# A change to a kernel

A Trainium2 kernel in raw Bass. Each change is traced through the code before it is run; then its result is given, and at the end why.

## The inputs

From the reference program:

~~~python
D_MODEL = 1024
BATCH = 1
SEQ = 512
DEPTH = 1
GRID_W = 64
N_HEADS = 8
HEAD_DIM = 64
ATTN_WIDTH = N_HEADS * HEAD_DIM
CONV_WIDTH = D_MODEL // 2
CONV_K = 3
WIN_ROWS_MAX = 8
WIN_COLS = 16
Q_COL_BLOCK = 16
KEY_COL_SPAN = 32
D_FF = 4 * D_MODEL
EPS = 1e-6
NEG_INF = -1e30
PROJ_SPLITS = [ATTN_WIDTH, ATTN_WIDTH, ATTN_WIDTH, CONV_WIDTH, CONV_WIDTH, CONV_WIDTH, D_MODEL]
PROJ_WIDTH = 3 * ATTN_WIDTH + 3 * CONV_WIDTH + 2 * D_MODEL
DEPTH_2 = 2
N_A_LAYERS = DEPTH_2 // 2
N_B_LAYERS = DEPTH_2 - N_A_LAYERS
D_FF_2 = 2816
RMS_EPS = 1e-6
RWKV_HEAD = 64
RWKV_HEADS = D_MODEL // RWKV_HEAD
DECAY_LORA = 64
AAA_LORA = 64
GATE_LORA = 128
GN_EPS = 64e-5
ATT_HEAD = 64
Q_HEADS = D_MODEL // ATT_HEAD
KV_HEADS = 4
GROUP = Q_HEADS // KV_HEADS
WINDOW = 128
BLOCK = 128
KV_WIDTH = KV_HEADS * ATT_HEAD
MASK_VALUE = -1e30
_drawn_inputs = setup_inputs
def setup_inputs(seed=0):
    out = dict(first_inputs(seed))
    for name, value in second_inputs(seed + 1).items():
        if name != "x":
            out[name + "_2"] = value
    return out
def setup_inputs(seed=0):
    import zlib
    import numpy as np
    out = dict(_drawn_inputs(seed))
    spreads = {}
    factors = {'q_norm_g': 8.0,
     'k_norm_g': 8.0,
     'rwkv_w1_2': 8.0,
     'rwkv_w2_2': 8.0,
     'rwkv_gn_b_2': 3.492,
     'attn_b_q_2': 8.0}
    for name, (base, spread) in spreads.items():
        noise = np.random.default_rng([zlib.crc32(name.encode()), seed]).standard_normal(out[name].shape)
        drawn = base * np.exp(spread * noise) if base else spread * noise
        out[name] = __import__('jax').numpy.asarray(drawn.astype(out[name].dtype))
    for name, factor in factors.items():
        out[name] = (out[name] * factor).astype(out[name].dtype)
    return out
~~~

## The kernel

This version passes the check below. Parts that the changes do not touch are left out, as marked.

~~~python
from contextlib import ExitStack
import numpy as np
from concourse import mybir
from concourse.alu_op_type import AluOpType as ALU
F32 = mybir.dt.float32
F32R = mybir.dt.float32r
ACT = mybir.ActivationFunctionType
AX_X = mybir.AxisListType.X
P = 128
T = 512
D = 1024
NT = D // P
SLAB = 2048
EPS = 1e-6
GN_EPS = 64e-5
# ... lines 16 to 31 left out
FIRST = {}
_n = 0
for _name, _k in _PARTS:
    FIRST[_name] = _n
    _n += _k
SLABS = _n
# ... lines 38 to 43 left out
    VEC[_name] = _v
    _v += _k
NVEC = _v
# ... lines 47 to 53 stand in the diff
NCST = _c0
def constants():
    c = np.zeros((P, NCST), np.float32)
# ... lines 57 to 62 left out
    for j in range(8):
        c[i, CST["sel"] + 16 * j + 2 * j + i // 64] = 1
    c[:, CST["mean"]] = 1 / D
    r, k = (i % 64)[:, None], np.arange(64)[None, :]
# ... lines 67 to 72 stand in the diff
        c[:, CST[f"lev{n}"]:CST[f"lev{n}"] + 64] = -(((r // s) % 2 == 1) & (k // s == r // s - 1)).astype(np.float32)
    return c
def spread_rows():
# ... lines 76 to 98 left out
def build(nc, x_in, stream, vec_in, cst_in, spread_in, restart_in, bias_in, mask_in, swa_in,
          x_out):
    ctx = ExitStack()
    with ctx:
# ... lines 103 to 111 left out
        work = sb("work", [P, 24, T])
        scratch = sb("scratch", [P, 4, T])
# ... lines 114 to 123 left out
        act_hi = nc.alloc_sbuf_tensor_at("act_hi", [P, NT, T], F32R, offset=base)
        act_lo = nc.alloc_sbuf_tensor_at("act_lo", [P, NT, T], F32R, offset=base + 8 * T * 4)
        hid_hi = nc.alloc_sbuf_tensor_at("hid_hi", [P, NT, T], F32R, offset=base + 16 * T * 4)
        hid_lo = nc.alloc_sbuf_tensor_at("hid_lo", [P, NT, T], F32R, offset=base + 24 * T * 4)
        ps = ctx.enter_context(nc.psum_tensor("ps", [P, 8, 512], F32))
        spill = nc.dram_tensor("spill", [8, P, NT, T], F32).ap()
        R_, K_, V_, LW_, A_, G_, Y_, BON_ = range(8)
        S = {n: sem(n) for n in (
# ... lines 132 to 136 left out
            "qk_sq", "qk_sum", "qk_mean", "qk_root", "qk_recip", "qk_bcast", "qk_done",
            "at_s", "at_max", "at_exp", "at_p", "at_pt", "at_ptsb", "at_vblk", "at_vt", "at_vtok", "at_o", "at_osb", "vtok_mm", "vtok_out",
            "t_made", "mix_made", "mix_hi", "mix_lo", "lora_mm", "lora_lo", "lora_out", "lora_g_out", "spilled",
# ... lines 140 to 147 stand in the diff
        def c(name, a=0, n=None, p0=0, p1=P):
            n = n if n is not None else {"ident": 128, "ones": 128, "blk64": 128, "blk1": 128, "sel": 16}.get(name, 64)
            return cst[p0:p1, CST[name] + a:CST[name] + a + n]
        def vec(name, k=0):
            return vecs[:, VEC[name] + k:VEC[name] + k + 1]
# ... lines 153 to 156 left out
        yflat = ybuf[:].rearrange("p k t -> p (k t)")
        def qk_squares(j):
            return area[:, (16 if j < 4 else 20) + j, :]
        spread, rows16, restart = yflat[:, 0:1024], yflat[0:16, 1024:1536], yflat[:, 1536:2048]
        rows16b = scratch[0:16, 2, :]
# ... lines 162 to 188 left out
        made = 0
# ... lines 190 to 192 left out
        AFTER_POST = {"ffn0_post": "lora", "mixer0_post": "ffn1_in0", "ffn1_post": "kv", "ffn2_post": "q2",
# ... lines 194 to 199 left out
        made = 0
# ... lines 201 to 210 left out
        STEPS = (16, 32)
        aflat = area[:].rearrange("p k t -> p (k t)")
        v_tiles = area[:, 24:32, :]
# ... lines 214 to 219 stand in the diff
        def in_a(m):
            return scratch[:, 3, :] if m % 2 == 0 else work[:, 21, :]
        def rw(name, m):
            if name in BY_TILE:
                return area[:, BY_TILE[name] + 8 * (m % 2), :]
            if name == "v":
                return area[:, 22 + m % 2, :]
            if name == "XT":
                return area[:, 6 + m % 2, :]
            if name[:2] == "LY":
                return work[:, 16 + int(name[2]), :]
            return area[:, SHARED[name], :]
        def before_turns(tile, level):
            return tile.rearrange("p (a b s) -> p a b s", b=2, s=2 << level)[:, :, 0, :]
        def after_turns(tile, level):
# ... lines 235 to 250 stand in the diff
        for n in range(5):
            NEEDS[f"LX{n}"] = (f"LY{n}", f"LT{n - 1}" if n else "KabT")
            NEEDS[f"LT{n}"] = (f"LY{n}", f"LT{n - 1}" if n else "KabT")
            if n:
                NEEDS[f"LY{n}"] = (f"LX{n - 1}",)
        JOB, OUT, BANK, BANK_BEFORE = {}, {}, {}, {}
# ... lines 257 to 273 stand in the diff
            k = work[64 * h:64 * h + 64, 4 + t // 4, :].rearrange("p (r c) -> p r c", c=64)
            return [k[:, :, NA_KEY0[t % 4]:NA_KEY0[t % 4] + 32]]
        def swa_q(t, h):
# ... lines 277 to 286 left out
        def _(sp):
            sp.dma_start(vecs[:], vec_in).then_inc(S["vecs_loaded"], 16)
            sp.dma_start(w_raw[:, 0, :], stream[0]).then_inc(raw_loaded[0], 16)
            sp.dma_start(x[:, 0:4, :], x_in[:, 0:4, :]).then_inc(S["x_loaded"], 16)
            sp.dma_start(x[:, 4:8, :], x_in[:, 4:8, :]).then_inc(S["x2_loaded"], 16)
            sp.dma_start(w_raw[:, 1, :], stream[1]).then_inc(raw_loaded[1], 16)
            sp.dma_start(cst[:], cst_in).then_inc(S["consts_loaded"], 16)
            sp.dma_start(work[:, 12:24, :], bias_in).then_inc(S["bias_loaded"], 16)
            sp.dma_start(area[:, 24:26, :].rearrange("p k t -> p (k t)")[:, 0:768], mask_in).then_inc(S["bias_loaded"], 16)
            def raw(begin, end):
                with sp.Fori(begin, end) as i:
# ... lines 298 to 303 stand in the diff
                sp.dma_start(IN_LW, spill[LW_][:, m]).then_inc(S["lw_loaded"], 16)
                if m >= 2:
                    sp.wait_ge(S["prep_done"], m - 1)
                sp.dma_start(in_a(m), spill[A_][:, m]).then_inc(S["a_loaded"], 16)
                sp.wait_ge(S["rk_made"], m)
                sp.dma_start(IN_K, spill[K_][:, m]).then_inc(S["k_loaded"], 16)
                sp.dma_start(IN_R, spill[R_][:, m]).then_inc(S["r_loaded"], 16)
                if m >= 2:
# ... lines 312 to 319 stand in the diff
            tt = nc.gpsimd.tensor_tensor
            def lo(n, s):
                pool.wait_ge(S["hi_made"], n + 1)
                tt(w_lo[:, s, :], w_raw[:, s, :], w_hi[:, s, :].bitcast(F32), ALU.subtract).then_inc(S["lo_made"], 1)
            def split(first, end):
# ... lines 325 to 330 left out
            def lo_by_halves(n, count):
                pool.wait_ge(S["hi_half"], count)
# ... lines 333 to 337 left out
            def rwkv_pool():
                pool.wait_ge(S["v_spilled"], 64)
                for m in range(1, NT):
# ... lines 341 to 347 left out
                    if m >= 2:
                        pool.wait_ge(S["dve_jobs"], OUT["Q", m - 2][1])
# ... lines 350 to 353 left out
                    tt(rw("dg", m).rearrange("p (n t) -> p n t", t=CH), c("eye").unsqueeze(1).broadcast_to([P, NCH, 64]),
                       grown[:, :, 64:65].broadcast_to([P, NCH, 64]), ALU.mult)
                    pool.wait_ge(S["dve_jobs"], OUT["spread", m][1])
                    tt(b, kkc, in_a(m), ALU.mult)
                    tt(rw("KK", m).rearrange("p (n t) -> p n t", t=CH), kkc.rearrange("p (n t) -> p n t", t=CH), grown[:, :, 0:64],
# ... lines 359 to 364 stand in the diff
                end = FIRST[AFTER_POST[name]] + 1 if name in AFTER_POST else SLABS - 1
# ... lines 366 to 372 stand in the diff
                    lo(end, 1)
                if name in WEIGHTS_EARLY:
                    lo_by_halves(end, WEIGHTS_EARLY[name] + 1)
                    done = end + 1
                for k in range(0, NT, 2) if name in PRE_AFTER else range(NT if name in AFTER_POST else 5):
                    pool.wait_ge(S["t_scaled"], T_BEFORE[name] + (k // 2 if name in PRE_AFTER else k) + 1)
                    tt(x[:, k, :], x[:, k, :], work[:, k, :], ALU.add).then_inc(S["x_made"], 1)
        @block.tensor
        def _(pe):
            mm = nc.tensor.matmul
            def slab_start(first, i, s):
                pe.wait_ge(S["lo_made"], i * 2 + (first + s + 1))
                if first or not isinstance(i, int):
                    pe.wait_ge(banks_free[s], i + first // 2)
            def slab(first, i, s, hi, lo, kt=8, middle=None, early=None, half=None):
                slab_start(first, i, s)
                for m in range(2):
                    for k in range(kt):
                        inst = product(s, m, k, hi, lo, k == kt - 1)
                        if m == 0 and k == 1 and early is not None:
                            early()
                    if m == 0 and half is not None:
                        inst.then_inc(half, 1)
# ... lines 396 to 406 stand in the diff
                with pe.Fori(begin, count // 2) as i:
                    for s in range(2):
                        slab(first, i, s, hi, lo, kt=kt)
            def eager_slab(first, hi, lo, kt, wait_tile):
                slab_start(first, 0, 0)
                for k in range(kt):
                    wait_tile(k)
                    for m in range(2):
                        inst = product(0, m, k, hi, lo, k == kt - 1)
                inst.then_inc(S["slab_mm"], 1)
# ... lines 417 to 420 left out
            def eager_out(key, first, kt):
                def pair_made(k):
# ... lines 423 to 425 left out
                    elif k % 2 == 0:
                        pe.wait_ge(banks_free[1], (first - kt) // 2 + k // 2 + 1)
                eager_slab(first, hid_hi, hid_lo, kt, pair_made)
            def pre_slabs(name, first, count, hi=act_hi, lo=act_lo):
                eager_slab(first, hi, lo, NT, lambda k: pe.wait_ge(S["ulo_made"], NT * SPLIT_NO[name] + k + 1))
                if name == "first":
                    pe.wait_ge(S["consts_loaded"], 16)
# ... lines 433 to 440 stand in the diff
                        else:
                            slab(first, i, s, hi, lo, kt=kt, half=S["half_mm"] if i + s == 2 else None)
                pe.wait_ge(S["sq_added"], NORM[name] + 1)
                sum_of(name, 0, True, False)
                sum_of(name, 1, False, False)
                pe.wait_ge(S["sq_made"], 4 * NORM[name] + 4)
                sum_of(name, 7, False, True).then_inc(S["sum_mm"], 1)
                stay_warm(1)
                spread_rms(name)
                stay_warm(4)
# ... lines 451 to 453 left out
            def wide_slab(first, s, hi, lo, k0):
                slab_start(first, 0, s)
                for m in range(4):
                    for k in range(4):
                        a = k * 512 + m * 128
                        wh, wl = w_hi[:, s, a:a + 128], w_lo[:, s, a:a + 128]
# ... lines 460 to 476 left out
            def ffn(f):
                for cn, kt in enumerate(FFN_CHUNKS):
# ... lines 479 to 488 left out
                    else:
                        post_slabs(f"ffn{f}_post", first + kt, hid_hi, hid_lo, kt=kt,
                                   eager=lambda: eager_out(key, first + kt, kt))
# ... lines 492 to 547 left out
                return inst
            def rwkv_job(kind, m):
                chunk = lambda tile, n: tile[:, 64 * n:64 * n + 64]
# ... lines 551 to 559 stand in the diff
                    half = out[:, 32 * n:32 * n + 32]
                    if kind[:2] == "LY":
                        inst = by_head(half, chunk(rw("KabT", m), n), before_turns(chunk(rw("X", m), n), int(kind[2])))
# ... lines 563 to 567 left out
                    elif kind == "y":
                        if n:
                            inst = by_head(chunk(out, n), state_of(n), chunk(rw("Q", m), n))
# ... lines 571 to 587 stand in the diff
                    if kind == "KabT":
                        pe.wait_ge(S["prep_done"], m + 1)
                    if kind == "vT":
                        pe.wait_ge(S["v_loaded"], 16 * (m + 1))
# ... lines 592 to 600 stand in the diff
                for m in range(NT):
                    pe.wait_ge(S["kk_sq"], m + 1)
                    inst = mm(ps[0:16, 7, :], c("sel", 16 * m), work[:, m, :], start=(m == 0), stop=(m == NT - 1))
# ... lines 604 to 612 left out
            def qk_spread(j):
                if j >= 4:
                    pe.wait_ge(S["qk_done"], j - 3)
                mm(ps[:, 4 + j % 4, :], spread[0:16, 128 * j:128 * j + 128], rows16, start=True, stop=True).then_inc(S["qk_bcast"], 1)
# ... lines 617 to 657 left out
            for j, (col, hi, lo) in enumerate(((0, act_hi, act_lo), (0, hid_hi, hid_lo), (128, act_hi, act_lo))):
                for k in range(NT):
                    pe.wait_ge(S["mix_lo"], NT * j + k + 1)
                    a = k * 256 + col
                    wh, wl = w_hi[:, 0, a:a + 128], w_lo[:, 0, a:a + 128]
# ... lines 663 to 668 left out
            for j in range(24):
# ... lines 670 to 675 left out
                wh, wl = w_hi[:, 1, a:a + 128], w_lo[:, 1, a:a + 128]
# ... lines 677 to 680 left out
                inst.then_inc(S["lora_mm"] if j < 23 else S["slab_mm"], 1)
            pe.wait_ge(S["banks1_free"], FIRST["r"] // 2)
            for name, j, hi, lo in (("r", 3, act_hi, act_lo), ("k", 4, hid_hi, hid_lo), ("v", 5, act_hi, act_lo)):
                eager_slab(FIRST[name], hi, lo, NT, lambda k: pe.wait_ge(S["mix_lo"], NT * j + k + 1))
                slab(FIRST[name], 0, 1, hi, lo, middle=kk_sums if name == "v" else None)
                if name != "v":
                    slabs(FIRST[name], 4, hi, lo, begin=1)
            slab(FIRST["v"], 1, 0, act_hi, act_lo)
            slab(FIRST["v"], 1, 1, act_hi, act_lo, middle=lambda: rwkv_pe(0, 1))
# ... lines 690 to 713 stand in the diff
            pre_slabs("mixer1_pre", FIRST["q2"], 4)
            for b in range(4):
                for a in range(2):
# ... lines 717 to 722 left out
            post_slabs("mixer1_post", FIRST["o2"], act_hi, act_lo,
                       eager=lambda: eager_slab(FIRST["o2"], act_hi, act_lo, NT, lambda k: pe.wait_ge(S["branch_made"], k + 2)))
            ffn(3)
        @block.scalar
        def _(act):
            af = nc.scalar.activation
            def hi_next(first, i, s):
                act.wait_ge(raw_loaded[1 - s], (i + (first // 2 + s + 1 if s else first // 2 + 1)) * 16)
                if first + s or not isinstance(i, int):
                    act.wait_ge(S["slab_mm"], i * 2 + (first + s))
                nc.scalar.copy(w_hi[:, 1 - s, :], w_raw[:, 1 - s, :]).then_inc(S["hi_made"], 1)
            def slabs(first, count, body=None, head=None):
# ... lines 735 to 742 left out
                begin = 1 if head is not None else 0
                end = first + count == SLABS
# ... lines 745 to 769 left out
            def pre(name, free, x_ready):
                act.wait_ge(S["slab_mm"], free)
                for k in range(NT):
                    x_ready(k)
                    dst = hid_hi if name == "kv" else act_hi
                    af(dst[:, k, :], x[:, k, :], ACT.Copy, scale=vec(GAIN[name], k)).then_inc(S["uhi_made"], 1)
                    if k % 2:
                        square_of_x(name, k // 2)
            def second_hi():
                for k in range(NT):
                    af(act_hi[:, k, :], x[:, k, :], ACT.Copy, scale=vec(GAIN["ffn2_pre"], k)).then_inc(S["uhi2_made"], 1)
# ... lines 781 to 786 left out
                return ready
            def x_after_slabs(first):
                return lambda k: act.wait_ge(banks_free[k // 2 % 2], first // 2 + k // 4 + 1)
# ... lines 790 to 798 stand in the diff
                    af(pairs(squares(name))[:, n], pairs(ybuf)[:, n], ACT.Square).then_inc(S["sq_made"], 1)
                if first + 4 < SLABS:
                    hi_next(first, 1, 1)
                preload(ACT.Sqrt)
                act.wait_ge(S["half_out"], POST_NO[name] + 1)
                af(squares(name)[:, 6, :], ybuf[:, 6, 0:T], ACT.Square).then_inc(S["half_sq"], 1)
                n = first + 5
                if name in WEIGHTS_EARLY:
                    act.wait_ge(raw_loaded[1], (n // 2 + 1) * 16)
                    act.wait_ge(S["slab_mm"], n - 1)
                    nc.scalar.copy(w_hi[:, 1, 0:1024], w_raw[:, 1, 0:1024]).then_inc(S["hi_half"], 1)
                act.wait_ge(banks_free[1], first // 2 + 2)
                af(squares(name)[:, 7, :], ybuf[:, 7, 0:T], ACT.Square).then_inc(S["sq_made"], 1)
                if name in WEIGHTS_EARLY:
                    nc.scalar.copy(w_hi[:, 1, 1024:2048], w_raw[:, 1, 1024:2048]).then_inc(S["hi_made"], 1)
                root(name)
# ... lines 815 to 840 left out
            def attention(a):
                g0, steps = 16 * a, STEPS[a]
                for t in range(steps + 3):
# ... lines 844 to 850 left out
                    if t < steps:
                        g, b, e = g0 + t, t % 3, t % 2
                        act.wait_ge(S["at_max"], g + 1)
                        for h in range(2):
                            inst = af(p_buf[:, b, h, :], p_buf[:, b, h, :], ACT.Exp,
                                      bias=small[:, 12 + 2 * e + h:13 + 2 * e + h],
                                      accum_out=small[:, 16 + 2 * e + h:17 + 2 * e + h])
                        if a == 1:
                            for h in range(2):
                                inst = af(small[:, 24 + 2 * e + h:25 + 2 * e + h],
                                          sinks[:, 2 * (t // 4) + h:2 * (t // 4) + h + 1], ACT.Exp,
                                          bias=small[:, 12 + 2 * e + h:13 + 2 * e + h])
# ... lines 863 to 895 left out
            def rwkv_act():
# ... lines 897 to 937 left out
                for n in range(4):
# ... lines 939 to 943 left out
                    if n == 1:
                        act.wait_ge(S["spilled"], 80)
                        act.wait_ge(S["mix_lo"], 6 * NT)
                        act.dma_start(IN_LW, spill[LW_][:, 0]).then_inc(S["lw_loaded"], 16)
                        act.dma_start(in_a(0), spill[A_][:, 0]).then_inc(S["a_loaded"], 16)
                        act.dma_start(IN_K, spill[K_][:, 0]).then_inc(S["k_loaded"], 16)
                        act.dma_start(IN_R, spill[R_][:, 0]).then_inc(S["r_loaded"], 16)
                        act.wait_ge(S["v_spilled"], 16)
                        act.dma_start(rw("v", 0), spill[V_][:, 0]).then_inc(S["v_loaded"], 16)
                        act.wait_ge(S["kk_max"], 1)
                        af(rows16, rows16, ACT.Sqrt).then_inc(S["kk_root"], 1)
# ... lines 955 to 957 left out
                    act.wait_ge(S["slab_mm"], FIRST["v"] + n + 1)
                    nc.scalar.copy(pairs(v_tiles)[:, n], banks(2 * s)).then_inc(banks_free[s], 1)
                    act.wait_ge(banks_free[s], FIRST["v"] // 2 + i + 1)
# ... lines 961 to 981 stand in the diff
                    act.wait_ge(S["prep_done"], m)
                af(kkc, IN_K, ACT.Copy, scale=vec("k_k", m)).then_inc(S["kkc_made"], 1)
                act.wait_ge(S["a_loaded"], 16 * (m + 1))
                af(rw("K", m), in_a(m), ACT.Identity, scale=vec("k_a", m), bias=oma[:, m:m + 1]).then_inc(S["at_made"], 1)
            def decays(m):
                act.wait_ge(S["cum_made"], m + 1)
                af(grown[:, :, 1:65], cum.rearrange("p (n t) -> p n t", t=CH), ACT.Exp, scale=-DECAY).then_inc(S["grown_made"], 1)
                act.wait_ge(S["grown_made"], m + 1)
                af(cum, cum, ACT.Exp, scale=DECAY).then_inc(S["inv_made"], 1)
            def rwkv_act_jobs():
                for kind, m in ORDER:
                    if kind == "LY0":
                        act.wait_ge(S["job_mm"], JOB[kind, m])
                        af(rk_sums, c("blk1"), ACT.Copy, scale=vec("r_k", m)).then_inc(S["rkw_made"], 1)
                        if m + 1 < NT:
# ... lines 997 to 1002 stand in the diff
                    p = ps[:, BANK[kind, m], :]
                    if kind == "U":
                        inst = af(rw("U", m), p, ACT.Copy, scale=-1.0)
# ... lines 1006 to 1013 left out
            nc.scalar.copy(w_hi[:, 0, :], w_raw[:, 0, :]).then_inc(S["hi_made"], 1)
            for k in range(NT):
                if k % 4 == 0:
                    act.wait_ge(S["x2_loaded"] if k else S["x_loaded"], 16)
                af(act_hi[:, k, :], x[:, k, :], ACT.Copy, scale=vec(GAIN["first"], k)).then_inc(S["uhi_made"], 1)
# ... lines 1019 to 1091 left out
        def _(dve):
            tt = nc.vector.tensor_tensor
            stt = nc.vector.scalar_tensor_tensor
            ts = nc.vector.tensor_scalar
            copy = nc.vector.tensor_copy
# ... lines 1097 to 1120 left out
            def lo_of_x(name, k):
                dve.wait_ge(S["uhi_made"], NT * SPLIT_NO[name] + k + 1)
                hi, lo = (hid_hi, hid_lo) if name == "kv" else (act_hi, act_lo)
# ... lines 1124 to 1142 left out
            def post_slabs(name, first, body):
                for n in range(3):
                    dve.wait_ge(S["slab_mm"], first + n + 1)
                    body(slice(2 * n, 2 * n + 2), banks(2 * (n % 2))).then_inc(banks_free[n % 2], 1)
                    if n == 2:
                        add_squares(name, 1)
                dve.wait_ge(S["half_mm"], POST_NO[name] + 1)
                body(slice(6, 7), banks(2, 1)).then_inc(S["half_out"], 1)
                add_squares(name, 2)
                dve.drain()
                dve.wait_ge(S["half_sq"], POST_NO[name] + 1)
                sq = squares(name)
                tt(sq[:, 0, :], sq[:, 0, :], sq[:, 6, :], ALU.add).then_inc(S["sq_added"], 1)
                dve.wait_ge(S["slab_mm"], first + 4)
                body(slice(7, 8), banks(3, 1)).then_inc(banks_free[1], 1)
# ... lines 1158 to 1239 left out
            def rwkv_dve():
# ... lines 1241 to 1251 left out
                for j in range(6):
                    hi, lo = (hid_hi, hid_lo) if j in (1, 4) else (act_hi, act_lo)
# ... lines 1254 to 1264 left out
                    for k in range(NT + 1):
                        e = NT * j + k
                        if k < NT:
# ... lines 1268 to 1271 left out
                            stt(out=scratch[:, 2 + k % 2, :], in0=ybuf[:, k, 0:T], scalar=vec(f"mu{MIX[j]}", k), in1=scratch[:, k % 2, :],
                                op0=ALU.mult, op1=ALU.add).then_inc(S["mix_made"], 1)
                        if k:
                            dve.wait_ge(S["mix_hi"], e)
                            dve.wait_ge(S["mix_made"], e)
                            tt(lo[:, k - 1, :], scratch[:, 2 + (k - 1) % 2, :], hi[:, k - 1, :].bitcast(F32), ALU.subtract).then_inc(S["mix_lo"], 1)
                dve.wait_ge(S["slab_mm"], FIRST["v"])
# ... lines 1279 to 1284 left out
                ts(rows16, ps[0:16, 7, :], 1e-24, None, ALU.max).then_inc(S["kk_max"], 1)
                dve.wait_ge(S["kk_root"], 1)
# ... lines 1287 to 1313 stand in the diff
                return tile.rearrange("p (n t) -> p n t", t=CH)
            def mask(name):
                return c(name).unsqueeze(1).broadcast_to([P, NCH, 64])
            def scan(m):
                dve.wait_ge(S["lw_loaded"], 16 * (m + 1))
                if m:
                    dve.wait_ge(S["prep_done"], m)
                nc.vector.tensor_tensor_scan(cum, restart, IN_LW, 0.0, ALU.mult, ALU.add).then_inc(S["cum_made"], 1)
            def products_0():
# ... lines 1323 to 1333 left out
                dve.wait_ge(S["job_mm"], JOB["spread", 0])
                tt(kkc, kkc, ps[:, BANK["spread", 0], :], ALU.mult).then_inc(S["dve_jobs"], 1)
                dve.drain()
                tt(b, kkc, in_a(0), ALU.mult)
                tt(chunks(rw("KK", 0)), chunks(kkc), grown[:, :, 0:64], ALU.mult)
                dve.drain()
                tt(b, b, cum, ALU.mult).then_inc(S["prep_done"], 1)
# ... lines 1341 to 1349 stand in the diff
                        inst.then_inc(S["dve_jobs"], 1)
                        continue
# ... lines 1352 to 1358 stand in the diff
                        tt(chunks(rw("KabT", m)), chunks(p), mask("strict"), ALU.mult)
                        dve.drain()
                        inst = tt(chunks(rw("XT", m)), chunks(rw("XT", m)), mask("eye"), ALU.add)
# ... lines 1362 to 1542 left out
def stream_of(a):
    out = np.zeros((SLABS, P, SLAB), np.float32)
    def put(name, w, width=256, tiles=None):
        kt = w.shape[0] // P
# ... lines 1547 to 1590 left out
def kernel(**inputs):
# ... lines 1592 to 1596 left out
    bias = np.stack([rpb[:, rel_r, rel_c[:, n, :]] for n in range(3)], 2).transpose(1, 0, 2, 3)
# ... lines 1598 to 1612 left out
~~~

## The check

Each version is built for the chip and then run in the instruction-level simulator with its race detector on. The run must end, and the outputs must be finite and agree with the reference within bounds. A version can fail by a data race, a semaphore race, a deadlock, NaN or inf, wrong values, a read of memory that it has not written, or a refusal by the build. The simulator fills memory that was never written with NaN and refuses most reads of bytes that still belong to an earlier tile. The race detector takes semaphore waits and drains, with what follows from them, as order. Queue order serves between TensorE's matmuls and transposes, except in the row-tile case below; on another engine it does not order a compute instruction's write after an earlier compute instruction's read, whatever the distance. It also counts as data races, when nothing orders them, two engines on one PSUM bank and 32-partition quadrant, reads included; two matmuls from different row tiles of one tiling mode into one bank and quadrant; and two Pool instructions in which different Q7 cores both read or both write the same 16 partitions, the cores being counted from each operand's start partition. A wait on an engine's compute instruction covers its earlier compute instructions. Most reads of SBUF or PSUM bytes last written under another tensor's name are refused, padding included.

## Change 1, to the kernel above

~~~diff
--- before.py
+++ after.py
@@ -47,7 +47,7 @@
 CST = {}
 _c0 = 0
 for _name, _k in [("ident", 128), ("ones", 128), ("blk64", 128), ("blk1", 128), ("sel", 128), ("mean", 1),
-                  ("strict", 64), ("incl", 64), ("eye", 64), ("firstT", 64), ("first", 64),
+                  ("strict", 64), ("incl", 64), ("eye", 64), ("cen", 64), ("firstT", 64), ("first", 64),
                   ("lev0", 64), ("lev1", 64), ("lev2", 64), ("lev3", 64), ("lev4", 64), ("sinks", 16)]:
     CST[_name] = _c0
     _c0 += _k
@@ -67,6 +67,7 @@
     c[:, CST["strict"]:CST["strict"] + 64] = r < k
     c[:, CST["incl"]:CST["incl"] + 64] = r <= k
     c[:, CST["eye"]:CST["eye"] + 64] = r == k
+    c[:, CST["cen"]:CST["cen"] + 64] = (r == k) - 1 / 64
     c[:, CST["firstT"]:CST["firstT"] + 64] = -((k % 2 == 1) & (r == k - 1)).astype(np.float32)
     c[:, CST["first"]:CST["first"] + 64] = -((r % 2 == 1) & (k == r - 1)).astype(np.float32)
     for n, s in enumerate((2, 4, 8, 16, 32)):
@@ -140,8 +141,7 @@
             "v_spilled", "lw_loaded", "a_loaded", "r_loaded", "k_loaded", "v_loaded", "kk_sq", "kk_sum", "kk_max", "kk_root", "kk_recip",
             "cum_made", "kkc_made", "at_made", "grown_made", "inv_made", "rkw_made", "rk_made", "prep_done",
             "job_mm", "dve_jobs", "act_jobs", "pe_waited",
-            "gn_loaded", "gn_mean", "gn_d", "gn_sq", "gn_sum", "gn_var", "gn_root", "gn_recip", "gn_bcast", "gn_scaled", "gn_affine",
-            "gn_gated", "gn_hi", "gn_lo",
+            "g_loaded", "g7_loaded", "gn_sq", "gn_root", "gn_affine", "gn_recip", "gn_gated", "gn_hi", "gn_lo",
         )}
         raw_loaded = (S["raw0_loaded"], S["raw1_loaded"])
         banks_free = (S["banks0_free"], S["banks1_free"])
@@ -214,6 +214,10 @@
         IN_LW, IN_K, IN_R = scratch[:, 0, :], scratch[:, 1, :], scratch[:, 2, :]
         cum, grown = yflat[:, 2048:2560], yflat[:, 2560:3080].rearrange("p (n t) -> p n t", t=65)
         kkc, rk_sums = yflat[:, 3080:3592], yflat[:, 3592:3720]
+        gn_var, gn_root, gn_rstd = yflat[:, 3720:3728], yflat[:, 3728:3736], yflat[:, 3736:3744]
+        gn_square = work[:, 23, :]
+        def gate(m):
+            return work[:, 22 if m < NT - 1 else 21, :]
         BY_TILE = {"R": 16, "KK": 17, "b": 18, "K": 19, "rk": 20, "dg": 21}
         SHARED = {"KabT": 0, "KakT": 1, "Kv": 2, "RkT": 3, "RbT": 4, "X": 5, "kT": 8, "bT": 9, "vT": 10, "KKT": 11,
                   "W": 12, "U": 13, "M": 14, "Q": 15, "C": 30, "S": 31}
@@ -235,16 +239,23 @@
             return tile.rearrange("p (a b s) -> p a b s", b=2, s=2 << level)[:, :, 1, :]
         def state_of(n):
             return rw("C", 0)[:, 0:64] if n == 1 else rw("S", 0)[:, 64 * n:64 * n + 64]
-        ROUND = [("W", -1), ("U", -1), ("LY0", 0), ("M", -1), ("C", -1), ("LX0", 0), ("LT0", 0), ("S1", -1), ("Q", -1), ("kT", 0),
-                 ("LY1", 0), ("S2", -1), ("Yo", -1), ("KakT", 0), ("LX1", 0), ("LT1", 0), ("S3", -1), ("bT", 0), ("RkT", 0),
-                 ("LY2", 0), ("S4", -1), ("vT", 0), ("RbT", 0), ("spread", 1), ("LX2", 0), ("LT2", 0), ("S5", -1), ("KKT", 0),
-                 ("LY3", 0), ("S6", -1), ("Kv", 0), ("LX3", 0), ("LT3", 0), ("y", -1), ("bonus", 0), ("LY4", 0),
-                 ("KabT", 1), ("X", 1), ("LT4", 0)]
+        ROUND = [("W", -1), ("U", -1), ("LY0", 0), ("gs", -2), ("M", -1), ("C", -1), ("LX0", 0), ("LT0", 0), ("gq", -2), ("S1", -1),
+                 ("Q", -1), ("kT", 0), ("LY1", 0), ("S2", -1), ("gr", -2), ("Yo", -1), ("KakT", 0), ("LX1", 0), ("LT1", 0), ("S3", -1),
+                 ("gx", -2), ("bT", 0), ("RkT", 0), ("LY2", 0), ("S4", -1), ("vT", 0), ("RbT", 0), ("spread", 1), ("LX2", 0), ("LT2", 0),
+                 ("S5", -1), ("KKT", 0), ("LY3", 0), ("S6", -1), ("Kv", 0), ("LX3", 0), ("LT3", 0), ("y", -1), ("LY4", 0),
+                 ("KabT", 1), ("LT4", 0), ("bonus", 0), ("X", 1)]
+        LAST = [("W", 7), ("U", 7), ("split", 1), ("gs", 6), ("out", 1), ("M", 7), ("C", 7), ("gq", 6), ("split", 2), ("out", 2), ("S1", 7),
+                ("Q", 7), ("split", 3), ("gr", 6), ("S2", 7), ("Yo", 7), ("S3", 7), ("gx", 6), ("out", 3), ("S4", 7), ("split", 4),
+                ("out", 4), ("S5", 7), ("split", 0), ("out", 0), ("S6", 7), ("split", 5), ("out", 5), ("y", 7), ("split", 6), ("out", 6),
+                ("gs", 7), ("gq", 7), ("gr", 7), ("gx", 7), ("split", 7)]
+        SPLITS = [tile for kind, tile in LAST if kind == "split"]
         ORDER = [("spread", 0), ("KabT", 0), ("X", 0)]
-        for m in range(NT + 1):
+        for m in range(NT):
             ORDER += [(kind, m + late) for kind, late in ROUND if 0 <= m + late < NT]
+        ORDER += LAST
+        NO_JOB = ("gq", "gr", "split", "out")
         BY_ACT = ("kT", "bT", "vT", "KKT", "Kv", "W", "U", "C", "Yo")
-        NEEDS = {"W": ("LT4", "KKT"), "U": ("LT4", "Kv"), "M": ("W", "bT"), "C": ("U", "kT", "vT", "bT"), "Q": ("W", "RbT"),
+        NEEDS = {"W": ("LT4", "KKT"), "U": ("LT4", "Kv"), "M": ("W", "bT"), "C": ("U", "kT", "vT", "bT"), "Q": ("W", "RbT"), "gs": ("y",),
                  "Yo": ("U", "vT", "RkT", "RbT"), "Kv": ("KakT", "vT"), "S1": ("M", "C"), "y": ("S6", "Q"), "LY0": ("KabT", "X")}
         for n in range(2, 7):
             NEEDS[f"S{n}"] = (f"S{n - 1}",)
@@ -257,17 +268,28 @@
         counts = {"dve_jobs": 0, "act_jobs": 0}
         in_bank = {}
         turn = 4
-        for n, job in enumerate(ORDER):
+        jobs = 0
+        last_turn = False
+        for job in ORDER:
+            if job == LAST[0]:
+                last_turn = True
+            if job[0] in NO_JOB:
+                continue
             engine = "act_jobs" if job[0] in BY_ACT else "dve_jobs"
             counts[engine] += 1
-            JOB[job], OUT[job] = n + 1, (engine, counts[engine])
-            if job[0][0] == "S":
+            jobs += 1
+            JOB[job], OUT[job] = jobs, (engine, counts[engine])
+            if job[0][0] == "S" or job[0] == "gs":
                 continue
-            BANK[job] = turn % 7
+            if last_turn:
+                BANK[job] = 2 + turn % 5 if job[0] != "gx" else 4 + job[1] % 2
+            else:
+                BANK[job] = turn % 7
             turn += 1
             if BANK[job] in in_bank:
                 BANK_BEFORE[job] = in_bank[BANK[job]]
             in_bank[BANK[job]] = job
+        LAST_IN_BANK = dict(in_bank)
         def na_q(t, h):
             return work[64 * h:64 * h + 64, t // 4, 128 * (t % 4):128 * (t % 4) + 128]
         def na_k(t, h):
@@ -298,6 +320,10 @@
                     for s in range(2):
                         sp.wait_ge(S["lo_made"], i * 2 + (s - 1))
                         sp.dma_start(w_raw[:, s, :], stream[i * 2 + s]).then_inc(raw_loaded[s], 16)
+            def load_gate(m):
+                if 1 <= m < NT - 1:
+                    sp.wait_ge(S["gn_gated"], m)
+                sp.dma_start(gate(m), spill[G_][:, m]).then_inc(S["g_loaded" if m < NT - 1 else "g7_loaded"], 16)
             raw(1, FIRST["rwkv_o"] // 2 + 1)
             for m in range(1, NT):
                 sp.wait_ge(S["cum_made"], m)
@@ -312,8 +338,11 @@
                     sp.wait_ge(S["dve_jobs"], OUT["bonus", m - 2][1])
                 sp.wait_ge(S["v_spilled"], 64)
                 sp.dma_start(rw("v", m), spill[V_][:, m]).then_inc(S["v_loaded"], 16)
-            sp.wait_ge(S["dve_jobs"], OUT["LT4", NT - 1][1])
-            sp.dma_start(work[:, 16:24, :], spill[G_]).then_inc(S["gn_loaded"], 16)
+                if m >= 2:
+                    load_gate(m - 2)
+            load_gate(NT - 2)
+            sp.wait_ge(S["prep_done"], NT)
+            load_gate(NT - 1)
             raw(FIRST["rwkv_o"] // 2 + 1, SLABS // 2)
         @block.gpsimd
         def _(pool):
@@ -359,6 +388,18 @@
                        ALU.mult)
                     pool.drain()
                     tt(b, b, cum, ALU.mult).then_inc(S["prep_done"], 1)
+                    if m >= 3:
+                        gated(m - 3)
+                gated(NT - 3)
+                lo(FIRST["rwkv_o"] + 1, 1)
+                gated(NT - 2)
+            def gated(m):
+                pool.wait_ge(S["gn_affine"], m + 1)
+                pool.wait_ge(S["dve_jobs"], OUT["gx", m][1])
+                pool.wait_ge(S["g_loaded"], 16 * (m + 1))
+                tt(work[:, m, :], work[:, m, :], work[:, 8 + m, :], ALU.add)
+                pool.drain()
+                tt(work[:, m, :], work[:, m, :], gate(m), ALU.mult).then_inc(S["gn_gated"], 1)
             lo(0, 0)
             done = 1
             for name, n in POST_NO.items():
@@ -366,7 +407,7 @@
                 if name == "mixer0_post":
                     split(done, FIRST["rwkv_o"] + 1)
                     rwkv_pool()
-                    done = FIRST["rwkv_o"] + 1
+                    done = FIRST["rwkv_o"] + 2
                 split(done, end)
                 done = end
                 if name not in AFTER_POST:
@@ -396,11 +437,11 @@
                     if m == 0 and middle is not None:
                         middle()
                 inst.then_inc(S["slab_mm"], 1)
-            def product(s, m, k, hi, lo, end):
+            def product(s, m, k, hi, lo, end, begin=None):
                 a = k * 256 + m * 128
                 wh, wl = w_hi[:, s, a:a + 128], w_lo[:, s, a:a + 128]
                 out = ps[:, 2 * s + m, :]
-                mm(out, wh, hi[:, k, :], start=(k == 0), stop=False)
+                mm(out, wh, hi[:, k, :], start=(k == 0) if begin is None else begin, stop=False)
                 mm(out, wh, lo[:, k, :], start=False, stop=False)
                 return mm(out, wl, hi[:, k, :], start=False, stop=end)
             def slabs(first, count, hi, lo, kt=8, begin=0):
@@ -433,8 +474,8 @@
                 slab(first, 0, 1, hi, lo, early=lambda: sums(name), middle=lambda: spread_rms(name))
                 if count > 2:
                     slabs(first, count, hi, lo, begin=1)
-            def post_slabs(name, first, hi, lo, kt=8, eager=None):
-                for i in range(2):
+            def post_slabs(name, first, hi, lo, kt=8, eager=None, begin=0):
+                for i in range(begin, 2):
                     for s in range(2):
                         if eager is not None and i + s == 0:
                             eager()
@@ -551,9 +592,20 @@
                 if kind[0] == "S":
                     n = int(kind[1])
                     return by_head(ps[:, 7, 64 * (n % 2):64 * (n % 2) + 64], chunk(rw("M", m), n), state_of(n))
+                if kind == "gs":
+                    heads = c("blk64").rearrange("p (h k) -> p h k", h=2)[:, :, 0]
+                    for t in range(4):
+                        inst = mm(ps[:, 7, 128 + 2 * t:130 + 2 * t], gn_square[:, 128 * t:128 * t + 128], heads, start=True, stop=True)
+                    return inst
                 out = ps[:, BANK[kind, m], :]
                 if kind == "spread":
                     return mm(out, spread[0:16, 128 * m:128 * m + 128], rows16, start=True, stop=True)
+                if kind == "gx":
+                    for t in range(4):
+                        for h in range(2):
+                            inst = mm(out[64 * h:64 * h + 64, 128 * t:128 * t + 128],
+                                      gn_rstd[:, 2 * t + h:2 * t + h + 1].broadcast_to([P, 64]), c("ident"), start=True, stop=True)
+                    return inst
                 if kind == "bonus":
                     return mm(out, rk_sums, rw("rk", m), start=True, stop=True)
                 for n in range(NCH):
@@ -571,17 +623,33 @@
                     else:
                         names = PRODUCTS[kind]
                         for i in range(0, len(names), 2):
-                            rhs = c("eye") if names[i + 1] is None else chunk(rw(names[i + 1], m), n)
+                            rhs = c("cen") if names[i + 1] is None else chunk(rw(names[i + 1], m), n)
                             inst = by_head(chunk(out, n), chunk(rw(names[i], m), n), rhs, start=(i == 0), stop=(i + 2 == len(names)))
+                return inst
+            def out_products(s, k, begin=False, end=False):
+                pe.wait_ge(S["gn_lo"], SPLITS.index(k) + 1)
+                for m in range(2):
+                    inst = product(s, m, k, hid_hi, hid_lo, end, begin)
                 return inst
             def rwkv_pe(begin, end):
                 seen = {}
-                def made(kind, m):
-                    name, count = OUT[kind, m]
+                def made(name, count):
                     if seen.get(name, 0) < count:
                         pe.wait_ge(S[name], count)
                         seen[name] = count
                 for kind, m in ORDER[begin:end]:
+                    if kind == "out":
+                        if m == SPLITS[0]:
+                            slab_start(FIRST["rwkv_o"], 0, 0)
+                            for b in range(2):
+                                made(*OUT[LAST_IN_BANK[b]])
+                        out_products(0, m, m == SPLITS[0])
+                    if kind in NO_JOB:
+                        continue
+                    if kind == "gs":
+                        pe.wait_ge(S["gn_sq"], m + 1)
+                    if kind == "gx":
+                        pe.wait_ge(S["gn_recip"], m + 1)
                     if kind == "spread":
                         pe.wait_ge(S["kk_recip"], 1)
                         pe.wait_ge(S["kkc_made"], m + 1)
@@ -592,9 +660,9 @@
                     if kind == "bonus":
                         pe.wait_ge(S["rkw_made"], m + 1)
                     for need in NEEDS.get(kind, ()):
-                        made(need, m)
+                        made(*OUT[need, m])
                     if (kind, m) in BANK_BEFORE:
-                        made(*BANK_BEFORE[kind, m])
+                        made(*OUT[BANK_BEFORE[kind, m]])
                     waited()
                     rwkv_job(kind, m).then_inc(S["job_mm"], 1)
             def kk_sums():
@@ -690,24 +758,19 @@
             rwkv_pe(1, 3)
             pe.wait_ge(banks_free[0], FIRST["rwkv_o"] // 2)
             pe.wait_ge(banks_free[1], FIRST["rwkv_o"] // 2)
-            rwkv_pe(3, len(ORDER))
-            for m in range(NT):
-                pe.wait_ge(S["dve_jobs"], OUT["y", NT - 1][1])
-                if m >= 2:
-                    pe.wait_ge(S["gn_d"], m - 1)
-                mm(ps[:, 4 + m % 2, :], c("blk64"), work[:, m, :], start=True, stop=True).then_inc(S["gn_mean"], 1)
-                if m:
-                    pe.wait_ge(S["gn_sq"], m)
-                    mm(ps[0:16, 6, :], c("sel", 16 * (m - 1)), scratch[:, (m - 1) % 2, :], start=(m == 1), stop=False).then_inc(S["gn_sum"], 1)
-            pe.wait_ge(S["gn_sq"], NT)
-            mm(ps[0:16, 6, :], c("sel", 16 * 7), scratch[:, 1, :], start=False, stop=True).then_inc(S["gn_sum"], 1)
-            pe.wait_ge(S["gn_recip"], 1)
-            for m in range(NT):
-                if m >= 2:
-                    pe.wait_ge(S["gn_scaled"], m - 1)
-                mm(ps[:, 4 + m % 2, :], spread[0:16, 128 * m:128 * m + 128], rows16, start=True, stop=True).then_inc(S["gn_bcast"], 1)
-            post_slabs("mixer0_post", FIRST["rwkv_o"], act_hi, act_lo,
-                       eager=lambda: eager_slab(FIRST["rwkv_o"], act_hi, act_lo, NT, lambda k: pe.wait_ge(S["gn_lo"], k + 1)))
+            rwkv_pe(3, ORDER.index(("gx", NT - 1)))
+            slab_start(FIRST["rwkv_o"], 0, 1)
+            for b in (2, 3):
+                engine, count = OUT[LAST_IN_BANK[b]]
+                pe.wait_ge(S[engine], count)
+            for k in SPLITS[:3]:
+                out_products(1, k, k == SPLITS[0])
+            rwkv_pe(ORDER.index(("gx", NT - 1)), len(ORDER))
+            for k in SPLITS[3:7]:
+                out_products(1, k)
+            out_products(0, 7, end=True).then_inc(S["slab_mm"], 1)
+            out_products(1, 7, end=True).then_inc(S["slab_mm"], 1)
+            post_slabs("mixer0_post", FIRST["rwkv_o"], hid_hi, hid_lo, begin=1)
             ffn(1)
             pre_slabs("kv", FIRST["kv"], 2, hid_hi, hid_lo)
             ffn(2)
@@ -790,9 +853,10 @@
             def hid_half(key, i, s, pair=None):
                 act.wait_ge(S["prod_made"], i + (PAIR_STEPS[key] + 1) if pair is None else i * 2 + (PAIR_STEPS[key] + s + 1))
                 nc.scalar.copy(pairs(hid_hi)[:, i if pair is None else pair], banks(2 * s)).then_inc(S["hid_hi_made"], 1)
-            def post_slabs(name, first, head=None):
+            def post_slabs(name, first, head=None, second=True):
                 for n in range(3):
-                    hi_next(first, n // 2, n % 2)
+                    if n or second:
+                        hi_next(first, n // 2, n % 2)
                     if n == 0 and head is not None:
                         head()
                     act.wait_ge(banks_free[n % 2], first // 2 + n // 2 + 1)
@@ -961,21 +1025,7 @@
                     act.dma_start(pairs(spill[V_])[:, n], pairs(v_tiles)[:, n]).then_inc(S["v_spilled"], 16)
                 act.wait_ge(S["v_spilled"], 64)
                 rwkv_act_jobs()
-                for m in range(NT):
-                    act.wait_ge(S["gn_d"], m + 1)
-                    if m >= 2:
-                        act.wait_ge(S["gn_sum"], m - 1)
-                    af(scratch[:, m % 2, :], work[:, m, :], ACT.Square).then_inc(S["gn_sq"], 1)
-                act.wait_ge(S["gn_var"], 1)
-                af(rows16b, rows16, ACT.Sqrt).then_inc(S["gn_root"], 1)
-                for m in range(NT + 1):
-                    if m < NT:
-                        act.wait_ge(S["gn_scaled"], m + 1)
-                        af(work[:, m, :], work[:, m, :], ACT.Identity, scale=vec("gn_g", m), bias=vec("gn_b", m)).then_inc(S["gn_affine"], 1)
-                    if m:
-                        act.wait_ge(S["gn_gated"], m)
-                        nc.scalar.copy(act_hi[:, m - 1, :], work[:, m - 1, :]).then_inc(S["gn_hi"], 1)
-                post_slabs("mixer0_post", FIRST["rwkv_o"])
+                post_slabs("mixer0_post", FIRST["rwkv_o"], second=False)
             def keys(m):
                 act.wait_ge(S["k_loaded"], 16 * (m + 1))
                 if m:
@@ -997,6 +1047,24 @@
                             keys(m + 1)
                     if kind == "LX0" and m + 1 < NT:
                         decays(m + 1)
+                    if kind == "LY0" and m + 1 == NT:
+                        hi_next(FIRST["rwkv_o"], 0, 0)
+                    if kind == "gs":
+                        act.wait_ge(S["dve_jobs"], OUT["y", m][1])
+                        if m:
+                            act.wait_ge(S["job_mm"], JOB["gs", m - 1])
+                        af(gn_square, work[:, m, :], ACT.Square).then_inc(S["gn_sq"], 1)
+                    if kind == "gq":
+                        act.wait_ge(S["dve_jobs"], OUT["gs", m][1])
+                        if m:
+                            act.wait_ge(S["gn_recip"], m)
+                        af(gn_root, gn_var, ACT.Sqrt).then_inc(S["gn_root"], 1)
+                        act.wait_ge(S["dve_jobs"], OUT["bonus", m][1])
+                        af(work[:, 8 + m, :], work[:, 8 + m, :], ACT.Identity, bias=vec("gn_b", m)).then_inc(S["gn_affine"], 1)
+                    if kind == "split":
+                        act.wait_ge(S["gn_gated"], m + 1)
+                        act.wait_ge(S["job_mm"], JOB["LT4", NT - 1])
+                        nc.scalar.copy(hid_hi[:, m, :], work[:, m, :]).then_inc(S["gn_hi"], 1)
                     if kind not in BY_ACT:
                         continue
                     act.wait_ge(S["job_mm"], JOB[kind, m])
@@ -1287,27 +1355,6 @@
                 nc.vector.reciprocal(rows16, rows16).then_inc(S["kk_recip"], 1)
                 products_0()
                 rwkv_dve_jobs()
-                for m in range(NT):
-                    dve.wait_ge(S["gn_mean"], m + 1)
-                    tt(work[:, m, :], work[:, m, :], ps[:, 4 + m % 2, :], ALU.subtract).then_inc(S["gn_d"], 1)
-                dve.wait_ge(S["gn_sum"], NT)
-                ts(rows16, ps[0:16, 6, :], 1 / 64, GN_EPS, ALU.mult, ALU.add).then_inc(S["gn_var"], 1)
-                dve.wait_ge(S["gn_root"], 1)
-                nc.vector.reciprocal(rows16, rows16b).then_inc(S["gn_recip"], 1)
-                for m in range(NT + 1):
-                    if m < NT:
-                        dve.wait_ge(S["gn_bcast"], m + 1)
-                        tt(work[:, m, :], work[:, m, :], ps[:, 4 + m % 2, :], ALU.mult).then_inc(S["gn_scaled"], 1)
-                    if m:
-                        w = work[:, m - 1, :]
-                        dve.wait_ge(S["gn_affine"], m)
-                        tt(w, w, work[:, 8 + m - 1, :], ALU.add)
-                        dve.drain()
-                        if m == 1:
-                            dve.wait_ge(S["gn_loaded"], 16)
-                        tt(w, w, work[:, 16 + m - 1, :], ALU.mult).then_inc(S["gn_gated"], 1)
-                        dve.wait_ge(S["gn_hi"], m)
-                        tt(act_lo[:, m - 1, :], w, act_hi[:, m - 1, :].bitcast(F32), ALU.subtract).then_inc(S["gn_lo"], 1)
                 post_slabs("mixer0_post", FIRST["rwkv_o"], lambda at, p: copy(ybuf[:, at, 0:T], p))
                 post("mixer0_post", 1.0)
             def chunks(tile):
@@ -1341,9 +1388,25 @@
             def rwkv_dve_jobs():
                 dve.wait_ge(S["v_spilled"], 64)
                 for kind, m in ORDER[1:]:
-                    if kind in BY_ACT:
+                    if kind in BY_ACT or kind in ("gq", "out"):
+                        continue
+                    if kind == "gr":
+                        dve.wait_ge(S["gn_root"], m + 1)
+                        if m:
+                            dve.wait_ge(S["job_mm"], JOB["gx", m - 1])
+                        nc.vector.reciprocal(gn_rstd, gn_root).then_inc(S["gn_recip"], 1)
+                        continue
+                    if kind == "split":
+                        dve.wait_ge(S["job_mm"], JOB["y" if m > 5 else "Q" if m == 0 else "LT4", NT - 1])
+                        dve.wait_ge(S["gn_hi"], SPLITS.index(m) + 1)
+                        tt(hid_lo[:, m, :], work[:, m, :], hid_hi[:, m, :].bitcast(F32), ALU.subtract).then_inc(S["gn_lo"], 1)
                         continue
                     dve.wait_ge(S["job_mm"], JOB[kind, m])
+                    if kind == "gs":
+                        if m:
+                            dve.wait_ge(S["gn_root"], m)
+                        ts(gn_var, ps[:, 7, 128:136], GN_EPS, None, ALU.add).then_inc(S["dve_jobs"], 1)
+                        continue
                     if kind[0] == "S" and kind != "spread":
                         n = int(kind[1])
                         inst = tt(state_of(n + 1), ps[:, 7, 64 * (n % 2):64 * (n % 2) + 64], rw("C", m)[:, 64 * n:64 * n + 64], ALU.add)
@@ -1352,7 +1415,17 @@
                     p = ps[:, BANK[kind, m], :]
                     level = int(kind[2]) if kind[0] == "L" else None
                     half = p[:, 0:256].rearrange("p (a s) -> p a s", s=2 << level) if kind[0] == "L" else None
-                    if kind == "spread":
+                    if kind == "gx":
+                        w = work[:, m, :]
+                        inst = stt(out=w, in0=w, scalar=vec("gn_g", m), in1=p, op0=ALU.mult, op1=ALU.mult)
+                        if m == NT - 1:
+                            dve.drain()
+                            dve.wait_ge(S["gn_affine"], NT)
+                            tt(w, w, work[:, 8 + m, :], ALU.add)
+                            dve.drain()
+                            dve.wait_ge(S["g7_loaded"], 16)
+                            tt(w, w, gate(m), ALU.mult).then_inc(S["gn_gated"], 1)
+                    elif kind == "spread":
                         inst = tt(kkc, kkc, p, ALU.mult)
                     elif kind == "KabT":
                         tt(chunks(rw("XT", m)), chunks(p), mask("firstT"), ALU.mult)
~~~

### Trace

1. Hunks in order.
- `CST` gains "cen" (64 columns), filled with (r==k) − 1/64.
- The semaphore list is replaced: `g_loaded`, `g7_loaded`, `gn_sq`, `gn_root`, `gn_affine`, `gn_recip`, `gn_gated`, `gn_hi`, `gn_lo`.
- New names: `gn_var/gn_root/gn_rstd` at yflat 3720:3744, `gn_square` at work 23, and `gate` at work 22 or 21.
- ROUND gains gs, gq, gr, gx at lag 2, and moves bonus and X after LT4. LAST, SPLITS and NO_JOB are new.
- Bank assignment: 2..6 in the last turn, with gx in 4 or 5. `LAST_IN_BANK` is added.
- SP: `load_gate`. Pool: `gated`, plus `lo(FIRST+1, 1)` moved earlier.
- PE: `product(begin)`, gs and gx jobs, the `None` right operand switched from "eye" to "cen", `out_products`, and a new tail.
- ACT: squares, root, affine and split. DVE: gs, gr, split and gx. The old normalisation loops are gone.

2. Constants and scratch. "cen" adds 256 B per partition, and `NCST` follows `_c0`. `gn_var` at 3720:3728 starts where `rk_sums` (3592:3720) stops, and 3744 is below 8·514 = 4112. The three names do not overlap each other.

3. Bank 7. gs writes columns 128:136 and S uses 0:128, so engines could meet in the bank. gs(m) needs y(m), whose dve count lies after S6(m), so all earlier DVE reads of bank 7 are done. DVE then reads gs, and the next PE write is S1, which needs M. M's dve count comes after gs in both ROUND and LAST. That count closes it.

4. gs arithmetic. The lhsT is `gn_square[:, 128t:128t+128]` and the rhs takes columns 0 and 64 of blk64, giving [128 tokens, 2 heads] in two columns. For t=3 the columns are 134:136. DVE adds only GN_EPS, which suits a blk64 of 1/64, as its former use for `gn_mean` implies. This is a variance only if y already has zero mean per head, because `gn_mean` and `gn_d` are removed.

5. gx arithmetic. `gn_rstd[:, 2t+h]` broadcast to [P,64] against ident gives rstd of token j on 64 rows of head h. Multiplied by gn_g and y on DVE, the formula is right. gr for m waits for JOB gx m−1 before overwriting `gn_rstd`. gq waits for `gn_recip` ≥ m before overwriting `gn_root`. gs on DVE waits for `gn_root` ≥ m before overwriting `gn_var`. The three small buffers are guarded in both directions.

6. Gate tiles. `gate(7)` is work 21, which is also in_a(7). SP waits for `prep_done` ≥ 8, the same kind of wait that guards the reload of `in_a`. For work 22, load_gate(1) waits for `gn_gated` 1, and load_gate(6) waits for `gn_gated` 6. load_gate(0) follows `cum_made`, behind `lw_loaded`, behind ACT's `spilled` 80, so spill[G_] is written. Earlier users of work 22 stand in omitted lines.

7. Can SP and Pool block each other? At SP m=3, load_gate(1) waits for gated(0), which Pool runs after prep 3. Prep 3 needs spread 3 from round 2, and gx(0) comes earlier in that round. Tile 3's inputs are already issued. Nothing circular appears.

8. hid tiles over RWKV tiles. hid_hi[k] is area 16+k and hid_lo[k] is 24+k.
- Tile 7 is odd, so R=24, KK=25, b=26, K=27, rk=28, dg=29, with C=30 and S=31.
- split 0 writes 24. It waits for JOB Q, and DVE's own read of R in Q is covered since S5's job needs S4's dve count.
- split 4 writes 28. Its LT4 wait precedes bonus in PE order, yet DVE has already waited for JOB bonus 7 in round 7.
- split 5 writes 29 after S6.
- splits 6 and 7 wait for JOB y, which needs S6.
These close.

9. Output product banks. Slab 0 accumulates in banks 0 and 1 while last-turn jobs use 2..6. The first out waits for LAST_IN_BANK[0] and [1]. Slab 1 uses banks 2 and 3 after waiting for their last readers, and gx 7 is in 4+1 = 5. SPLITS is 1,2,3,4,0,5,6,7; begin is true only for k=1 and end for k=7. Each open group has its own bank, so no start clears another's bits.

10. Where does the mean go now? The changed line is `rhs = c("cen") if names[i + 1] is None else chunk(rw(names[i + 1], m), n)`. `by_head` computes lhsT.T @ rhs. With "eye" it is a plain transpose; with "cen" it yields the transpose minus its mean over 64 channels. For vT this is the intended trick: Kv, U, C, Yo and the state are linear in vT along the value channel, so y comes out centred. Bonus reads `rw("v", m)` and is not affected.

11. Which other products have None? PRODUCTS is in omitted lines, so this rests on the printed tiles.
- kT and bT have a natural partner in `rw("dg")`, the diagonal built from eye times the decay at column 64.
- KKT is made from KK with `grown[:, :, 0:64]` folded in already, so it needs an undecayed transpose.
- SHARED and BY_TILE hold no identity tile, so the only identity reachable through PRODUCTS is the None case, formerly c("eye").
- The branches printed beside it are LY, y, S, gs, spread, gx and bonus; an omitted five-line stretch sits among the level jobs.
KKT therefore most likely takes the None path with vT, and the line makes no distinction by kind.

12. Effect for KKT. With mean-free KKT, W = XTᵀ·KKT loses its per-token mean over key channels. W feeds M (with bT) and Q (with RbT), so the state transition and the read-out use the wrong removal key. The key channel has no invariance to centring. Chunk 0 starts from no state, but every later chunk and S1..S6 is affected. Numbers stay finite, and the error is of the order of the channel mean of kk, well above rounding.

13. Remaining: ACT's `hi_next(FIRST["rwkv_o"], 0, 0)` in round 7 supplies `hi_made` for Pool's `lo(FIRST+1, 1)`, and `second=False` drops the duplicate. Pool sets done to FIRST+2, matching. post_slabs starts at i=1 with two slabs already counted. The counts agree.

14. Weighing. Waits and banks traced hold, and the gate reload and hid overlays are closed by named counts. The centred identity applied to every None operand is the standing fault, with KKT transposed wrongly and no sync symptom. The uncertainty is the unseen PRODUCTS. The forecast is a run that ends with finite but wrong outputs.

Verdict before the run: it gives wrong values (chance of passing: 22 in 100).

### Result

The version passed the check.

## Why change 1 passed

A near version failed with a semaphore race:

~~~text
SemaphoreRace: Pool (I-404) waits for semaphore $200 g_loaded >= 112, which can be met by SP (I-169) (incremented it to 112) and also by SP (I-171) (incremented it to 128): on hardware the wait may pass after either.
~~~

From that version to this one:

~~~diff
--- before.py
+++ after.py
@@ -142,5 +142,5 @@
             "cum_made", "kkc_made", "at_made", "grown_made", "inv_made", "rkw_made", "rk_made", "prep_done",
             "job_mm", "dve_jobs", "act_jobs", "pe_waited",
-            "g_loaded", "gn_sq", "gn_root", "gn_affine", "gn_recip", "gn_gated", "gn_hi", "gn_lo",
+            "g_loaded", "g7_loaded", "gn_sq", "gn_root", "gn_affine", "gn_recip", "gn_gated", "gn_hi", "gn_lo",
         )}
         raw_loaded = (S["raw0_loaded"], S["raw1_loaded"])
@@ -324,5 +324,5 @@
                 if 1 <= m < NT - 1:
                     sp.wait_ge(S["gn_gated"], m)
-                sp.dma_start(gate(m), spill[G_][:, m]).then_inc(S["g_loaded"], 16)
+                sp.dma_start(gate(m), spill[G_][:, m]).then_inc(S["g_loaded" if m < NT - 1 else "g7_loaded"], 16)
             raw(1, FIRST["rwkv_o"] // 2 + 1)
             for m in range(1, NT):
@@ -1424,5 +1424,5 @@
                             tt(w, w, work[:, 8 + m, :], ALU.add)
                             dve.drain()
-                            dve.wait_ge(S["g_loaded"], 16 * NT)
+                            dve.wait_ge(S["g7_loaded"], 16)
                             tt(w, w, gate(m), ALU.mult).then_inc(S["gn_gated"], 1)
                     elif kind == "spread":
~~~

`load_gate(7)` is the fragile place. It waits only for `prep_done` ≥ 8, not for `gated(6)`, so its DMA can be in flight with `load_gate(6)`.

In the near version both incremented `g_loaded`. Pool's wait for tile 6, `16 * (m + 1)` = 112, could be met by the SP instruction that took it to 112 or by the one that took it to 128. These are likely the loads of tiles 6 and 7. The message shows the rule broken: an increment that a wait does not count must not be able to meet it in place of one that it counts. The Trainium skill's DMA page gives the physical reason: two DMAs in flight on one semaphore mix their engine completions.

Here `"g_loaded" if m < NT - 1 else "g7_loaded"` separates them, and DVE waits for `g7_loaded` ≥ 16, which only one DMA raises. Among the seven loads left on `g_loaded`, `load_gate(m)` for m = 1 to 6 waits for `gn_gated` ≥ m. Pool raises that only after its own wait for `g_loaded` ≥ 16·m, so the previous load has landed. The values 16 to 112 therefore each have one source.

The pass also shows that `c("cen")` does not spoil the results. Which operands it centres stands in `PRODUCTS`, which is not printed.

On a chip. No chip run of this version is shown, and a pass in the simulator leaves that open.

The trace in hindsight. The wrong forecast starts from step 11. From the absence of an identity tile it concluded that "KKT therefore most likely takes the None path with vT". That was inference about an unprinted table. Steps 12 and 14 then treated it as a fault, and the passing run contradicts the wrong values they forecast. The printed lines could support only an open question there, not a finding.

Step 6 visited the gate loads but tested only reuse of the buffers work 21 and 22 and whether `spill[G_]` is written before the first load. It never asked which DMA can meet each count. The `prep_done` wait before `load_gate(NT - 1)` does not hold this load until tile 6's has landed and been consumed, and the choice between `"g_loaded"` and `"g7_loaded"` is what makes that safe. Step 13's "The counts agree" did not include these counts. No second fault was named apart from the centring.

To carry over. When DMA loads are spread through a pipeline, check for each wait on their semaphore that the next DMA raising it is ordered after that wait or after the increments that the wait counts. For a load ordered after neither, its own semaphore, as `g7_loaded` here, is one cure.
